# A change to a kernel

A Trainium2 kernel in Tile for eight cores. Each change is traced through the code before it is run; then its result is given, and at the end why.

## The inputs

From the reference program:

~~~python
D_MODEL = 2048
BATCH = 1
SEQ = 256
DEPTH = 1
POOL_WIDTH = D_MODEL // 2
POOL_WINDOWS = (2, 4, 8, 16)
POOL_GROUP = POOL_WIDTH // len(POOL_WINDOWS)
LRU_WIDTH = D_MODEL // 2
LRU_HEADS = 8
LRU_HEAD_DIM = LRU_WIDTH // LRU_HEADS
CONV_WIDTH = 4
LRU_C = 8.0
MIX_WIDTH = POOL_WIDTH + LRU_WIDTH
IN_PROJ_WIDTH = POOL_WIDTH + 2 * LRU_WIDTH
PEER_HEADS = 8
PEER_N_KEYS = 128
PEER_N_EXPERTS = PEER_N_KEYS * PEER_N_KEYS
PEER_D_KEY = 256
PEER_HALF = PEER_D_KEY // 2
PEER_TOPK = 16
PEER_CHUNK = 128
EPS = 1e-6
kernel_name = "hybrid_pool_rglru_peer_block"
_drawn_inputs = setup_float32
def setup_float32(seed: int = 0) -> dict:
    key = jax.random.key(0)
    ks = jax.random.split(key, 24)
    L = DEPTH
    f32 = jnp.float32
    def nrm(k, shape, scale):
        return jax.random.normal(k, shape, f32) * scale
    a0 = jax.random.uniform(ks[12], (L, LRU_WIDTH), f32, 0.9, 0.999) ** (1.0 / LRU_C)
    lru_lambda = jnp.log(a0) - jnp.log1p(-a0)
    return {
        "x": nrm(ks[0], (BATCH, SEQ, D_MODEL), 1.0),
        "norm1_g": 1.0 + nrm(ks[1], (L, D_MODEL), 0.02),
        "w_in": nrm(ks[2], (L, D_MODEL, IN_PROJ_WIDTH), D_MODEL ** -0.5),
        "pool_w": nrm(ks[3], (L, len(POOL_WINDOWS), POOL_GROUP, POOL_GROUP), POOL_GROUP ** -0.5),
        "pool_b": nrm(ks[4], (L, len(POOL_WINDOWS), POOL_GROUP), 0.01),
        "pool_scale": 1.0 + nrm(ks[5], (L, POOL_WIDTH), 0.02),
        "conv_w": nrm(ks[6], (L, CONV_WIDTH, LRU_WIDTH), CONV_WIDTH ** -0.5),
        "conv_b": nrm(ks[7], (L, LRU_WIDTH), 0.01),
        "gate_a_w": nrm(ks[8], (L, LRU_HEADS, LRU_HEAD_DIM, LRU_HEAD_DIM), LRU_HEAD_DIM ** -0.5),
        "gate_a_b": nrm(ks[9], (L, LRU_HEADS, LRU_HEAD_DIM), 0.01),
        "gate_x_w": nrm(ks[10], (L, LRU_HEADS, LRU_HEAD_DIM, LRU_HEAD_DIM), LRU_HEAD_DIM ** -0.5),
        "gate_x_b": nrm(ks[11], (L, LRU_HEADS, LRU_HEAD_DIM), 0.01),
        "lru_lambda": lru_lambda,
        "w_out": nrm(ks[13], (L, MIX_WIDTH, D_MODEL), MIX_WIDTH ** -0.5),
        "norm2_g": 1.0 + nrm(ks[14], (L, D_MODEL), 0.02),
        "peer_wq": nrm(ks[15], (L, D_MODEL, PEER_HEADS * PEER_D_KEY), D_MODEL ** -0.5),
        "peer_keys1": nrm(ks[16], (L, PEER_HEADS, PEER_N_KEYS, PEER_HALF), PEER_HALF ** -0.5),
        "peer_keys2": nrm(ks[17], (L, PEER_HEADS, PEER_N_KEYS, PEER_HALF), PEER_HALF ** -0.5),
        "peer_u": nrm(ks[18], (L, PEER_N_EXPERTS, D_MODEL), D_MODEL ** -0.5),
        "peer_v": nrm(ks[19], (L, PEER_N_EXPERTS, D_MODEL), PEER_HEADS ** -0.5),
        "norm_f_g": 1.0 + nrm(ks[20], (D_MODEL,), 0.02),
    }
def setup_float32(seed=0):
    import zlib
    import numpy as np
    out = dict(_drawn_inputs(seed))
    spreads = {}
    factors = {'pool_b': 4.14,
     'pool_scale': 2.853,
     'gate_a_b': 64.0,
     'gate_x_b': 64.0,
     'norm_f_g': 8.265,
     'conv_b': 4.642,
     'norm2_g': 4.314}
    for name, (base, spread) in spreads.items():
        noise = np.random.default_rng([zlib.crc32(name.encode()), seed]).standard_normal(out[name].shape)
        drawn = base * np.exp(spread * noise) if base else spread * noise
        out[name] = __import__('jax').numpy.asarray(drawn.astype(out[name].dtype))
    for name, factor in factors.items():
        out[name] = (out[name] * factor).astype(out[name].dtype)
    return out
def setup_inputs():
    return {k: jnp.asarray(v).astype(jnp.bfloat16) for k, v in setup_float32(0).items()}
~~~

## The kernel

This version passes the check below.

~~~python
import concourse.bass as bass
from concourse import mybir
from concourse.kernels.custom_comms.operand import DstId, remote_transfer
from concourse.replica_groups import get_hbm_peer
BF = mybir.dt.bfloat16
F32 = mybir.dt.float32
U16 = mybir.dt.uint16
U32 = mybir.dt.uint32
ALU = mybir.AluOpType
ACTF = mybir.ActivationFunctionType
AX = mybir.AxisListType
RANK = ("core_a", "core_b", "hbm")
GROUPS = [list(range(8))]
EPS = 1e-6
NEG = -3.0e38
def input_shard_spec():
    return {
        "x": (None, None, "hbm"),
        "norm1_g": (None, "hbm"),
        "w_in": (None, "hbm", None),
        "pool_w": (None, ("core_a", "core_b"), None, "hbm"),
        "pool_b": (None, ("core_a", "core_b"), "hbm"),
        "pool_scale": (None, RANK),
        "conv_w": (None, None, RANK),
        "conv_b": (None, RANK),
        "gate_a_w": (None, RANK, None, None),
        "gate_a_b": (None, RANK, None),
        "gate_x_w": (None, RANK, None, None),
        "gate_x_b": (None, RANK, None),
        "lru_lambda": (None, RANK),
        "w_out": (None, None, ("hbm", "core_a", "core_b")),
        "peer_wq": (None, None, RANK),
        "peer_keys1": (None, RANK, None, None),
        "peer_keys2": (None, RANK, None, None),
        "peer_u": (None, RANK, None),
    }
def allgather(cc, sem, out, in_, pattern, sizes=None):
    inc = cc.remote_dma_broadcast_einops(out, in_, remote_sem=sem, repeat=pattern, sizes=sizes)
    cc.wait_inc(sem, inc, acquire=[out])
def pair_send(tc, cc, sem, dst, src):
    for arm in tc.SwitchCoreId([mybir.EngineType.Pool], n=128):
        peer = get_hbm_peer(arm.pa)
        cc.remote_dma_fused([
            remote_transfer(dst_ids=[DstId(rid=peer.peer_routing_id, pnc=peer.peer_pid)],
                            dma_engine_mask=peer.peer_dma_mask, remote_sem=sem.sem, src=src, dst=dst)
        ])
    cc.wait_inc(sem, 16, acquire=[dst])
def alltoall(cc, sem, out, in_, pattern, sizes=None):
    inc = cc.remote_dma_broadcast_einops(out, in_, remote_sem=sem, rearrange=pattern, sizes=sizes)
    cc.wait_inc(sem, inc, acquire=[out])
def kernel(tc, ins, outs):
    nc = tc.nc
    ET = mybir.EngineType
    with (
        tc.tile_pool(name="sb", bufs=1) as sb,
        tc.tile_pool(name="ps", bufs=1, space=bass.MemoryType.PSUM) as ps,
    ):
        pid = nc.partition_id()
        with tc.manual_schedule(engines={ET.PE, ET.Activation, ET.DVE, ET.Pool, ET.SP}):
            body(tc, nc, sb, ps, pid, ins, outs)
def body(tc, nc, sb, ps, pid, ins, outs):
    V, S, T, G = nc.vector, nc.scalar, nc.tensor, nc.gpsimd
    def tile(shape, dt, name, tag=None, bufs=None):
        return sb.tile(shape, dt, name=name, tag=tag or name, bufs=bufs)
    def ps_t(shape, dt, name):
        return ps.tile(shape, dt, name=name, tag="T", bufs=2)
    def ps_m(shape, dt, name):
        return ps.tile(shape, dt, name=name, tag="M", bufs=2)
    def ps_a(shape, dt, name):
        return ps.tile(shape, dt, name=name, tag="A", bufs=4)
    def after(inst, mark):
        tc.add_manual_dep(inst, mark.name,
                          mybir.DependencyInfo(mybir.DependencyClass.Sync, mybir.DependencyReason.DATA),
                          reason="paced load")
    marks = tile([128, 4], F32, "marks")
    quad = pid // 2
    side = pid % 2
    other = 1 - side
    x_d = ins["x"][0]
    x = tile([128, 2, 1024], BF, "x", "slotT7")
    for a in range(2):
        (nc.sync, S)[a].dma_start(out=x[:, a], in_=x_d[a * 128 : (a + 1) * 128, :])
    pr1 = tile([8, 128], BF, "pr1")
    pr2 = tile([6, 128], BF, "pr2")
    pr4 = tile([4, 128], BF, "pr4")
    pr3 = tile([32, 128], BF, "pr3")
    S.dma_start(out=pr1[:], in_=ins["norm1_g"][0].rearrange("(k p) -> k p", p=128))
    S.dma_start(out=pr2[0:4], in_=ins["conv_w"][0])
    idf = tile([128, 128], F32, "idf")
    idb = tile([128, 128], BF, "idb")
    G.memset(idf[:], 0.0)
    G.affine_select(out=idf[:], in_=idf[:], compare_op=ALU.not_equal, fill=1.0, base=0,
                    pattern=[[-1, 128]], channel_multiplier=1)
    V.tensor_copy(out=idb[:], in_=idf[:])
    yall = tile([128, 2, 8, 256], BF, "yall", "slotX")
    rx_s = tile([128, 2], F32, "rx_s")
    rx_l = tile([128, 256], F32, "rx_l", "slotT4")
    rx_g = tile([128, 256], BF, "rx_g", "slotT5")
    rx_p = tile([128, 2, 256], BF, "rx_p", "slotT6")
    block_y = tc.collective(replica_groups=GROUPS, sems=6, stream="y",
                            shared_outs=[yall[:], rx_s[:], rx_l[:], rx_g[:], rx_p[:]])
    cc_y = block_y.__enter__()
    wtab = tile([128, 8], F32, "wtab")
    for g in range(4):
        G.memset(wtab[:, 2 * g : 2 * g + 2], float(2 << g))
    wcol = tile([128, 1], F32, "wcol")
    L = tile([128, 13, 256], F32, "L", "slotL")
    val, pm = L[:, 9:11], L[:, 11:13]
    tpos, P = tile([128, 17], F32, "tpos"), tile([128, 2, 256], BF, "P")
    G.iota(tpos[:], pattern=[[1, 17]], base=1, channel_multiplier=0, allow_small_or_imprecise_dtypes=True)
    G.tensor_copy(out=wcol[:], in_=wtab[:, bass.ds(pid, 1)])
    G.iota(val, pattern=[[-128, 2], [1, 256]], base=0, channel_multiplier=-1, allow_small_or_imprecise_dtypes=True)
    V.tensor_scalar(out=tpos[:], in0=tpos[:], scalar1=wcol[:], scalar2=None, op0=ALU.min)
    V.reciprocal(out=tpos[:], in_=tpos[:])
    rw = tpos[:, 16:17]
    V.tensor_scalar(out=tpos[:, 0:16], in0=tpos[:, 0:16], scalar1=wcol[:], scalar2=None, op0=ALU.mult)
    wis = [tile([128, 8, 512], BF, "wi0", "slotB0"), tile([128, 8, 256], BF, "wi1", "slotB1")]
    wi_d = ins["w_in"][0].rearrange("(k p) c -> p k c", p=128)
    gw = tile([128, 2, 128], BF, "gw")
    pw = tile([128, 2, 128], BF, "pw")
    for k in range(0, 8, 4):
        nc.sync.dma_start(out=wis[0][:, k : k + 4, 0:256], in_=wi_d[:, k : k + 4, bass.ds(quad * 256 + 1024, 256)])
    nc.sync.dma_start(out=pr2[4:5], in_=ins["conv_b"][:, :])
    nc.sync.dma_start(out=pr2[5:6], in_=ins["lru_lambda"][:, :])
    nc.sync.dma_start(out=wis[0][:, :, 256:512], in_=wi_d[:, :, bass.ds(quad * 256 + 2048, 256)])
    nc.sync.dma_start(out=gw[:, 0], in_=ins["gate_a_w"][0, 0])
    nc.sync.dma_start(out=gw[:, 1], in_=ins["gate_x_w"][0, 0])
    nc.sync.dma_start(out=pw[:], in_=ins["pool_w"][0, 0].rearrange("(i p) j -> p i j", p=128))
    nc.sync.dma_start(out=wis[1][:], in_=wi_d[:, :, bass.ds(quad * 256, 256)])
    nc.sync.dma_start(out=pr4[0:1], in_=ins["gate_a_b"][0])
    nc.sync.dma_start(out=pr4[1:2], in_=ins["gate_x_b"][0])
    nc.sync.dma_start(out=pr4[2:3], in_=ins["pool_b"][0])
    nc.sync.dma_start(out=pr4[3:4], in_=ins["pool_scale"][:, :])
    keys = tile([128, 2, 128], BF, "keys")
    for i in range(2):
        nc.sync.dma_start(out=keys[:, i], in_=ins[f"peer_keys{i + 1}"][0, 0])
    u_d = ins["peer_u"][0]
    u_st = {}
    def load_u(j, mark=None, cols=(slice(0, 2048),)):
        jp, i = divmod(j, 2)
        if jp not in u_st:
            tag = {3: "slotB0", 4: "slotB1", 7: "slotX"}.get(jp, "slotU")
            u_st[jp] = tile([128, 2, 2048], BF, f"u{jp}", tag, 3 if tag == "slotU" else None)
        for c in cols:
            d = nc.sync.dma_start(out=u_st[jp][:, i, c], in_=u_d[j * 128 : (j + 1) * 128, c])
            if mark is not None:
                after(d.ins, mark)
    wo = tile([128, 16, 256], BF, "wo", "slotO")
    wo_d = ins["w_out"][0].rearrange("(k p) c -> p k c", p=128)
    x_own = tile([128, 2, 256], BF, "x_own")
    nhalf = tile([128, 2], F32, "nhalf")
    G.memset(nhalf[:], -0.5)
    onesf = tile([128, 128], F32, "onesf")
    G.memset(onesf[:], 1.0)
    onesb = tile([128, 128], BF, "onesb")
    G.memset(onesb[:], 1.0)
    epsc = tile([128, 1], F32, "epsc")
    G.memset(epsc[:], EPS)
    def rstd(out, ss_ap):
        S.activation(out=out, in_=ss_ap, func=ACTF.Sqrt, scale=1.0 / 2048, bias=epsc[:])
        V.reciprocal(out=out, in_=out)
    def warm(n, name):
        w = ps_m([128, 128], F32, name)
        for _ in range(n):
            T.matmul(w[:], lhsT=idb[:], rhs=idb[:], start=True, stop=True)
    pc = tile([128, 64], F32, "pc")
    g1c, g2c, gfc = pc[:, 0:16], pc[:, 32:48], pc[:, 48:64]
    cw = [pc[:, 16 + i : 17 + i] for i in range(4)]
    cb, lam, gab, gxb, pb, psc = (pc[:, 20 + i : 21 + i] for i in range(6))
    warm(18, "w0")
    p1 = ps_m([128, 8], BF, "p1")
    T.transpose(p1[:], pr1[:], idb[0:8, 0:8])
    V.tensor_copy(out=pc[:, 0:8], in_=p1[:])
    xg = tile([128, 8, 256], BF, "xg", "slotH", 1)
    ss = tile([128, 2], F32, "ss")
    r1 = tile([128, 2], F32, "r1")
    junk = tile([128, 2, 1024], BF, "junk", "slotO2")
    col = tile([128, 13], F32, "col")
    ab, ey, w1, lw, dd, ls = (col[:, i : i + 1] for i in range(6))
    ls4, nls4, hga, hgx = (col[:, 6 + i : 7 + i] for i in range(4))
    pbs = col[:, 12:13]
    pn = tile([128, 2, 256], F32, "pn", "slotT0")[:]
    G.tensor_scalar(out=pm, in0=val, scalar1=wcol[:], scalar2=rw, op0=ALU.is_lt, op1=ALU.mult)
    for a in range(2):
        S.activation(out=junk[:, a], in_=x[:, a], func=ACTF.Square, accum_out=ss[:, a : a + 1])
    pair_send(tc, cc_y, cc_y.sems[2], rx_s[:], ss[:])
    for a, k0, k1 in ((0, 0, 8), (1, 0, 5), (1, 5, 8)):
        tp = (ps_a if k0 else ps_t)([128, k1 - k0, 128], BF, f"xT{a}{k0}")
        for k in range(k0, k1):
            T.transpose(tp[:, k - k0], x[:, a, k * 128 : (k + 1) * 128], idb[:])
        cols = slice(a * 128, a * 128 + 128)
        if k0 == 0:
            V.tensor_tensor(out=xg[:, 0:k1, cols], in0=tp[:],
                            in1=pc[:, 0:k1].unsqueeze(2).to_broadcast([128, k1, 128]), op=ALU.mult)
        else:
            for k in range(k0, k1):
                S.activation(out=xg[:, k, cols], in_=tp[:, k - k0], func=ACTF.Copy, scale=pc[:, k : k + 1])
    warm(10, "w1")
    p2 = ps_m([128, 6], BF, "p2")
    T.transpose(p2[:], pr2[:], idb[0:6, 0:6])
    V.tensor_copy(out=pc[:, 16:22], in_=p2[:])
    V.tensor_scalar(out=ab, in0=lam, scalar1=-1.0, scalar2=None, op0=ALU.mult)
    V.tensor_tensor(out=ab, in0=ab, in1=lam, op=ALU.min)
    S.activation(out=ey, in_=ab, func=ACTF.Exp)
    V.tensor_scalar(out=w1, in0=ey, scalar1=1.0, scalar2=None, op0=ALU.add)
    S.activation(out=lw, in_=w1, func=ACTF.Ln)
    G.tensor_tensor(out=r1[:], in0=ss[:], in1=rx_s[:], op=ALU.add)
    G.tensor_scalar(out=r1[:], in0=r1[:], scalar1=1.0 / 2048, scalar2=EPS, op0=ALU.mult, op1=ALU.add)
    G.tensor_tensor(out=r1[:], in0=r1[:], in1=nhalf[:], op=ALU.pow)
    rb_ps = ps_m([128, 256], F32, "rb_ps")
    wo_parts = [wo_d[:, 8:16], wo_d[:, 0:8]]
    def in_mm(name, c0, head):
        acc = ps_a([128, 256], F32, name)
        ms = []
        for k in range(8):
            m = T.matmul(acc[:], lhsT=wis[0][:, k, bass.ds(head * 128 + c0, 128)], rhs=xg[:, k],
                         start=k == 0, stop=k == 7)
            ms.append(m)
        return acc, ms
    lru_tx, ms = in_mm("lru_tx", 0, other)
    pay_l = tile([128, 256], F32, "pay_l", "slotT3")
    V.tensor_copy(out=pay_l[:], in_=lru_tx[:])
    pair_send(tc, cc_y, cc_y.sems[3], rx_l[:], pay_l[:])
    d = nc.sync.dma_start(out=wo[:, 8:16], in_=wo_parts[0])
    after(d.ins, ms[7].ins)
    dgs = []
    for a in range(2):
        dg = tile([128, 128], F32, f"dg{a}")
        V.tensor_scalar(out=dg[:], in0=idf[:], scalar1=r1[:, a : a + 1], scalar2=None, op0=ALU.mult)
        dgs.append(dg)
    G.tensor_scalar(out=pn, in0=val, scalar1=0.0, scalar2=None, op0=ALU.is_ge)
    lru_ps, ms = in_mm("lru_ps", 0, side)
    d = nc.sync.dma_start(out=wo[:, 0:8], in_=wo_parts[1])
    after(d.ins, ms[7].ins)
    for a in range(2):
        T.matmul(rb_ps[:, a * 128 : (a + 1) * 128], lhsT=onesf[:], rhs=dgs[a][:], start=True, stop=True)
    rb1 = tile([128, 256], F32, "rb1")
    S.copy(out=rb1[:], in_=rb_ps[:])
    gat_tx, ms = in_mm("gat_tx", 256, other)
    pay_g = tile([128, 256], BF, "pay_g", "slotT2")
    S.copy(out=pay_g[:], in_=gat_tx[:])
    S.activation(out=col[:, 10:11], in_=w1, func=ACTF.Tanh)
    p4 = ps_m([128, 4], BF, "p4")
    T.transpose(p4[:], pr4[:], idb[0:4, 0:4])
    gat_ps, _ = in_mm("gat_ps", 256, side)
    xpad = tile([128, 3 + 256], F32, "xpad")
    V.memset(xpad[:, 0:3], 0.0)
    xc, ta, tx, aa, tn, a2, hs, gg, gs = (L[:, i] for i in range(9))
    load_u(0, ms[7].ins)
    load_u(1)
    nc.sync.dma_start(out=pr3[0:16], in_=ins["norm2_g"][0].rearrange("(k p) -> k p", p=128))
    nc.sync.dma_start(out=pr3[16:32], in_=ins["norm_f_g"][:].rearrange("(k p) -> k p", p=128))
    pair_send(tc, cc_y, cc_y.sems[4], rx_g[:], pay_g[:])
    G.tensor_tensor(out=pm, in0=pm, in1=pn, op=ALU.mult)
    G.tensor_tensor(out=pm[:, 0, 0:16], in0=pm[:, 0, 0:16], in1=tpos[:, 0:16], op=ALU.mult)
    G.tensor_scalar(out=pn, in0=val, scalar1=0.0, scalar2=-1.0, op0=ALU.is_equal, op1=ALU.mult)
    V.tensor_scalar(out=dd, in0=w1, scalar1=-1.0, scalar2=1e-30, op0=ALU.add, op1=ALU.add)
    V.reciprocal(out=dd, in_=dd)
    V.scalar_tensor_tensor(out=lw, in0=lw, scalar=1e-30, in1=dd, op0=ALU.add, op1=ALU.mult)
    V.tensor_tensor(out=lw, in0=lw, in1=ey, op=ALU.mult)
    V.tensor_scalar(out=ls, in0=lam, scalar1=0.0, scalar2=None, op0=ALU.min)
    V.tensor_tensor(out=ls, in0=ls, in1=lw, op=ALU.subtract)
    V.tensor_scalar(out=ls4, in0=ls, scalar1=4.0, scalar2=None, op0=ALU.mult)
    V.tensor_scalar(out=nls4, in0=ls, scalar1=-4.0, scalar2=None, op0=ALU.mult)
    V.tensor_tensor(out=xpad[:, 3:], in0=lru_ps[:], in1=rx_l[:], op=ALU.add)
    V.tensor_tensor(out=xpad[:, 3:], in0=xpad[:, 3:], in1=rb1[:], op=ALU.mult)
    up_ps = [ps_a([128, 256], F32, f"up_ps{a}") for a in range(2)]
    pay_p = tile([128, 2, 256], BF, "pay_p", "slotT1")
    def pool_mm(a, k0, k1):
        for k in range(k0, k1):
            m = T.matmul(up_ps[a][:], lhsT=xg[:, k, a * 128 : (a + 1) * 128], rhs=wis[1][:, k], start=k == 0,
                         stop=k == 7)
        return m
    def pool_pay(a):
        S.activation(out=pay_p[:, a], in_=up_ps[a][:], func=ACTF.Copy, scale=r1[:, a : a + 1])
    pool_mm(0, 0, 8)
    pool_mm(1, 0, 3)
    V.tensor_scalar(out=xc, in0=xpad[:, 0:256], scalar1=cw[0], scalar2=cb, op0=ALU.mult, op1=ALU.add)
    for k in range(1, 4):
        V.scalar_tensor_tensor(out=xc, in0=xpad[:, k : k + 256], scalar=cw[k], in1=xc, op0=ALU.mult, op1=ALU.add)
    V.tensor_copy(out=pc[:, 22:26], in_=p4[:])
    V.tensor_scalar(out=hga, in0=gab, scalar1=0.5, scalar2=None, op0=ALU.mult)
    V.tensor_scalar(out=hgx, in0=gxb, scalar1=0.5, scalar2=None, op0=ALU.mult)
    V.tensor_tensor(out=pbs, in0=pb, in1=psc, op=ALU.mult)
    V.tensor_tensor(out=gg, in0=gat_ps[:], in1=rx_g[:], op=ALU.add)
    V.tensor_tensor(out=gg, in0=gg, in1=rb1[:], op=ALU.mult)
    V.tensor_tensor(out=gs, in0=gg, in1=gg, op=ALU.mult)
    V.tensor_scalar(out=gs, in0=gs, scalar1=0.7978845608028654 * 0.044715, scalar2=0.7978845608028654,
                    op0=ALU.mult, op1=ALU.add)
    V.tensor_tensor(out=gs, in0=gs, in1=gg, op=ALU.mult)
    xcb = tile([128, 256], BF, "xcb")
    S.copy(out=xcb[:], in_=xc)
    ga_ps = ps_m([128, 256], F32, "ga_ps")
    T.matmul(ga_ps[:], lhsT=gw[:, 0], rhs=xcb[:], start=True, stop=True)
    gx_ps = ps_m([128, 256], F32, "gx_ps")
    T.matmul(gx_ps[:], lhsT=gw[:, 1], rhs=xcb[:], start=True, stop=True)
    m = pool_mm(1, 3, 8)
    warm(20, "w4")
    pool_pay(0)
    S.activation(out=ta, in_=ga_ps[:], func=ACTF.Tanh, scale=0.5, bias=hga)
    pool_pay(1)
    pair_send(tc, cc_y, cc_y.sems[5], rx_p[:], pay_p[:])
    wq = tile([128, 16, 256], BF, "wq", "slotQ")
    d = nc.sync.dma_start(out=wq[:], in_=ins["peer_wq"][0].rearrange("(k p) c -> p k c", p=128))
    after(d.ins, m.ins)
    load_u(2)
    G.tensor_tensor(out=P[:], in0=pm, in1=pn, op=ALU.add)
    G.tensor_copy(out=x_own[:], in_=x[:, :, bass.ds(quad * 256, 256)])
    S.activation(out=aa, in_=ta, func=ACTF.Exp, scale=ls4, bias=ls4)
    S.activation(out=tn, in_=ta, func=ACTF.Tanh, scale=nls4, bias=nls4)
    S.activation(out=tx, in_=gx_ps[:], func=ACTF.Tanh, scale=0.5, bias=hgx)
    S.activation(out=gs, in_=gs, func=ACTF.Tanh)
    V.tensor_tensor(out=a2, in0=aa, in1=aa, op=ALU.mult)
    V.scalar_tensor_tensor(out=tn, in0=a2, scalar=1.0, in1=tn, op0=ALU.add, op1=ALU.mult)
    S.activation(out=tn, in_=tn, func=ACTF.Sqrt)
    us = tile([128, 2, 256], BF, "us")
    for a in range(2):
        V.scalar_tensor_tensor(out=us[:, a], in0=up_ps[a][:], scalar=r1[:, a : a + 1], in1=rx_p[:, a],
                               op0=ALU.mult, op1=ALU.add)
    V.scalar_tensor_tensor(out=tx, in0=tx, scalar=1.0, in1=xc, op0=ALU.add, op1=ALU.mult)
    V.scalar_tensor_tensor(out=gg, in0=gs, scalar=1.0, in1=gg, op0=ALU.add, op1=ALU.mult)
    dps = ps_m([128, 2, 256], F32, "dps")
    for i in range(2):
        for a in range(2):
            T.matmul(dps[:, i], lhsT=us[:, a, i * 128 : (i + 1) * 128], rhs=P[:, a], start=a == 0, stop=a == 1)
    dT = tile([128, 2, 256], BF, "dT")
    S.copy(out=dT[:], in_=dps[:])
    V.tensor_tensor(out=tx, in0=tn, in1=tx, op=ALU.mult)
    V.tensor_tensor_scan(out=hs, data0=aa, data1=tx, initial=0.0, op0=ALU.mult, op1=ALU.add)
    yl = tile([128, 256], BF, "yl")
    V.scalar_tensor_tensor(out=yl[:], in0=gg, scalar=0.25, in1=hs, op0=ALU.mult, op1=ALU.mult)
    warm(5, "w5")
    yp_ps = ps_m([128, 256], F32, "yp_ps")
    for i in range(2):
        T.matmul(yp_ps[:], lhsT=pw[:, i], rhs=dT[:, i], start=i == 0, stop=i == 1)
    yp = tile([128, 256], BF, "yp")
    S.activation(out=yp[:], in_=yp_ps[:], func=ACTF.Identity, scale=psc, bias=pbs)
    allgather(cc_y, cc_y.sems[0], yall[:, 1], yl[:], "R p f -> S p R f")
    allgather(cc_y, cc_y.sems[1], yall[:, 0], yp[:], "R p f -> S p R f")
    block_y.__exit__(None, None, None)
    m = G.memset(marks[:, 0:1], 0.0)
    load_u(3, m.ins)
    hall = tile([128, 8, 2, 256], BF, "hall", "slotH", 1)
    hres = tile([128, 8, 2, 2, 16], BF, "hres")
    SR = tile([128, 8, 256], BF, "SR")
    SR1 = tile([128, 2, 8, 128], BF, "SR1")
    rts = [tile([128, 3, 16], F32, f"rt{a}") for a in range(2)]
    block_m = tc.collective(replica_groups=GROUPS, sems=8, stream="m",
                            shared_outs=[hall[:], hres[:], SR[:], SR1[:], rts[0][:], rts[1][:]])
    cc_m = block_m.__enter__()
    m = G.memset(marks[:, 0:1], 0.0)
    load_u(4, m.ins)
    iota128 = tile([128, 128], BF, "iota128")
    G.iota(iota128[:], pattern=[[1, 128]], base=0, channel_multiplier=0, allow_small_or_imprecise_dtypes=True)
    iotaE = tile([128, 128], BF, "iotaE")
    G.iota(iotaE[:], pattern=[[8, 2], [16, 8], [1, 8]], base=0, channel_multiplier=0,
           allow_small_or_imprecise_dtypes=True)
    iotap = tile([128, 1], F32, "iotap")
    G.iota(iotap[:], pattern=[[0, 1]], base=0, channel_multiplier=1, allow_small_or_imprecise_dtypes=True)
    blk = tile([128, 128], F32, "blk")
    G.memset(blk[:], 0.0)
    G.affine_select(out=blk[:], in_=blk[:], compare_op=ALU.is_gt, fill=1.0, base=1 - 16,
                    pattern=[[-16, 8], [0, 16]], channel_multiplier=1)
    G.affine_select(out=blk[:], in_=blk[:], compare_op=ALU.is_ge, fill=0.0, base=0,
                    pattern=[[-16, 8], [0, 16]], channel_multiplier=1)
    p3 = ps_m([128, 32], BF, "p3")
    T.transpose(p3[:], pr3[:], idb[0:32, 0:32])
    V.tensor_copy(out=pc[:, 32:64], in_=p3[:])
    g2own = tile([128, 2], F32, "g2own")
    V.tensor_copy(out=g2own[:], in_=g2c[:, bass.ds(side * 8 + quad * 2, 2)])
    uTs = {}
    def make_uT_half(j, h, eng):
        jp, i2 = divmod(j, 2)
        if i2 == 0 and h == 0:
            uTs[jp] = tile([128, 2, 16, 128], BF, f"uT{jp}", f"slotT{jp}")
        tp = ps_t([128, 8, 128], BF, f"uTp{j}_{h}")
        for i in range(8):
            k = h * 8 + i
            T.transpose(tp[:, i], u_st[jp][:, i2, k * 128 : (k + 1) * 128], idb[:])
        dst = uTs[jp][:, i2, h * 8 : h * 8 + 8]
        if eng == "V":
            V.tensor_copy(out=dst, in_=tp[:])
        else:
            S.copy(out=dst, in_=tp[:])
    def make_uT(j, eng):
        for h in range(2):
            make_uT_half(j, h, eng[h])
    make_uT(0, "VS")
    make_uT_half(1, 0, "V")
    h_ps = [ps_a([128, 256], F32, f"h_ps{j}") for j in range(2)]
    for c in (1, 0):
        for j in range(2):
            for r in range(8):
                T.matmul(h_ps[j][:], lhsT=wo[:, c * 8 + r, j * 128 : (j + 1) * 128], rhs=yall[:, c, r],
                         start=c == 1 and r == 0, stop=c == 0 and r == 7)
            if c == 1:
                for a in range(2):
                    T.matmul(h_ps[j][:, a * 128 : (a + 1) * 128], lhsT=x_own[:, a, j * 128 : (j + 1) * 128],
                             rhs=idb[:], start=False, stop=False)
    hown = tile([128, 2, 256], BF, "hown")
    hpay = tile([128, 2, 256], BF, "hpay")
    for j in range(2):
        V.tensor_scalar(out=hpay[:, j], in0=h_ps[j][:], scalar1=g2own[:, j : j + 1], scalar2=None, op0=ALU.mult)
        S.copy(out=hown[:, j], in_=h_ps[j][:])
    for j in range(2):
        allgather(cc_m, cc_m.sems[7 * j], hall[:, :, j], hpay[:, j], "R p f -> S p R f")
    m = G.memset(marks[:, 1:2], 0.0)
    load_u(5, m.ins)
    for j in range(6, 14):
        load_u(j)
    def send_hres():
        alltoall(cc_m, cc_m.sems[1], hres[:], hown[:], "R p j (a S t) -> S p R j a t", sizes=dict(a=2, t=16))
    kT_ps = ps_m([128, 2, 128], BF, "kT_ps")
    for i in range(2):
        T.transpose(kT_ps[:, i], keys[:, i], idb[:])
    kT = tile([128, 2, 128], BF, "kT")
    V.tensor_copy(out=kT[:], in_=kT_ps[:])
    make_uT_half(1, 1, "S")
    make_uT(2, "SV")
    def block_of(r):
        return r % 2 * 4 + r // 2
    def owner_of(c):
        return c % 4 * 2 + c // 4
    qT = tile([128, 2, 256], BF, "qT")
    q_ps = [ps_a([128, 256], F32, f"q_ps{i}") for i in range(2)]
    for j in range(2):
        for i in range(2):
            for r in range(8):
                T.matmul(q_ps[i][:], lhsT=wq[:, 2 * block_of(r) + j, i * 128 : (i + 1) * 128], rhs=hall[:, r, j],
                         start=j == 0 and r == 0, stop=j == 1 and r == 7)
    for i in range(2):
        S.copy(out=qT[:, i], in_=q_ps[i][:])
    scs = []
    for a in range(2):
        s_ps = ps_a([128, 2, 128], F32, f"s_ps{a}")
        for i in range(2):
            T.matmul(s_ps[:, i], lhsT=qT[:, i, a * 128 : (a + 1) * 128], rhs=kT[:, i], start=True, stop=True)
        sc = tile([128, 2, 128], F32, f"sc{a}")
        S.copy(out=sc[:], in_=s_ps[:])
        scs.append(sc)
    SSb = tile([128, 2, 2048], BF, "SSb", "slotL")
    SS = SSb[:, 0:1].rearrange("p x (s j a t) -> p x s j a t", s=8, j=8, a=2)
    SS1 = SSb[:, 1].rearrange("p (x s j t) -> p x s j t", x=2, s=8, j=8)
    sa_ps = {}
    def stage_a(j, part=None, kh=None):
        jp, i2 = divmod(j, 2)
        n0, n1 = (0, 256) if part is None else (part * 128, part * 128 + 128)
        if kh != 1:
            sa_ps[j] = ps_a([128, n1 - n0], F32, f"sa{j}_{part}")
        sa = sa_ps[j][:]
        for k in range(16) if kh is None else range(kh * 8, kh * 8 + 8):
            T.matmul(sa, lhsT=uTs[jp][:, i2, k], rhs=hall[:, owner_of(k // 2), k % 2, n0:n1], start=k == 0, stop=k == 15)
        if kh == 0:
            return
        if part is None:
            dst = SS[:, 0, :, j].rearrange("p s a t -> p a s t")
            src = sa.rearrange("p (a s t) -> p a s t", a=2, s=8)
        else:
            dst = SS1[:, part, :, j - 8]
            src = sa.rearrange("p (s t) -> p s t", s=8)
        S.copy(out=dst, in_=src)
    def exchange_s(part=None):
        if part is None:
            alltoall(cc_m, cc_m.sems[2], SR[:], SS[:, 0].rearrange("p s j a t -> p s (j a t)"), "R p S f -> S p R f")
        else:
            alltoall(cc_m, cc_m.sems[3 + part], SR1[:, part], SS1[:, part].rearrange("p s j t -> p s (j t)"),
                     "R p S f -> S p R f")
    iota16 = iota128[:, 0:16]
    I3s = []
    def topk(a):
        sc = scs[a]
        v16 = tile([128, 2, 16], F32, f"v16{a}", "v16", 2)
        ix = tile([128, 2, 16], U16, f"ix{a}", "ix", 2)
        for i in range(2):
            tmp = tile([128, 128], F32, f"mr{a}{i}", "mr", 2)
            V.max(out=v16[:, i, 0:8], in_=sc[:, i])
            V.match_replace(out=tmp[:], in_to_replace=v16[:, i, 0:8], in_values=sc[:, i], imm_value=NEG)
            V.max(out=v16[:, i, 8:16], in_=tmp[:])
            V.max_index(out=ix[:, i, 0:8], in_max=v16[:, i, 0:8], in_values=sc[:, i])
            V.max_index(out=ix[:, i, 8:16], in_max=v16[:, i, 8:16], in_values=tmp[:])
        ixb = tile([128, 2, 16], BF, f"ixb{a}", "ixb", 2)
        V.tensor_copy(out=ixb[:], in_=ix[:])
        cand = tile([128, 16, 16], F32, f"cand{a}", "cand", 1)
        V.tensor_tensor(out=cand[:], in0=v16[:, 0].unsqueeze(2).to_broadcast([128, 16, 16]),
                        in1=v16[:, 1].unsqueeze(1).to_broadcast([128, 16, 16]), op=ALU.add)
        tv = tile([128, 16], F32, f"tv{a}", "tv", 2)
        pos = tile([128, 16], U16, f"pos{a}", "pos", 2)
        cf = cand[:].rearrange("p a b -> p (a b)")
        tmp2 = tile([128, 256], F32, f"mc{a}", "mc", 1)
        V.max(out=tv[:, 0:8], in_=cf)
        V.match_replace(out=tmp2[:], in_to_replace=tv[:, 0:8], in_values=cf, imm_value=NEG)
        V.max(out=tv[:, 8:16], in_=tmp2[:])
        V.max_index(out=pos[:, 0:8], in_max=tv[:, 0:8], in_values=cf)
        V.max_index(out=pos[:, 8:16], in_max=tv[:, 8:16], in_values=tmp2[:])
        pab = tile([128, 2, 16], U16, f"pab{a}", "pab", 2)
        V.tensor_scalar(out=pab[:, 0], in0=pos[:], scalar1=4, scalar2=None, op0=ALU.logical_shift_right)
        V.tensor_scalar(out=pab[:, 1], in0=pos[:], scalar1=15, scalar2=None, op0=ALU.bitwise_and)
        pabf = tile([128, 2, 16], BF, f"pabf{a}", "pabf", 2)
        V.tensor_copy(out=pabf[:], in_=pab[:])
        eq = tile([128, 2, 16, 16], BF, f"eq{a}", "eq", 1)
        V.tensor_tensor(out=eq[:], in0=pabf[:].unsqueeze(3).to_broadcast([128, 2, 16, 16]),
                        in1=iota16.unsqueeze(1).unsqueeze(1).to_broadcast([128, 2, 16, 16]), op=ALU.is_equal)
        V.tensor_tensor(out=eq[:], in0=eq[:], in1=ixb[:].unsqueeze(2).to_broadcast([128, 2, 16, 16]), op=ALU.mult)
        I3 = tile([128, 3, 16], F32, f"I3{a}", "I3", 2)
        V.tensor_reduce(out=I3[:, 0:2], in_=eq[:], axis=AX.X, op=ALU.add)
        V.tensor_scalar(out=I3[:, 2], in0=tv[:], scalar1=tv[:, 0:1], scalar2=None, op0=ALU.subtract)
        I3s.append(I3)
    idxu = tile([128, 2, 16], U32, "idxu")
    i2b = tile([128, 2, 16], BF, "i2b")
    i1b = tile([128, 2, 16], BF, "i1b")
    def send_routes(a):
        pt_ps = ps_m([16, 3, 128], F32, f"pt_ps{a}")
        for c in range(3):
            last = T.transpose(pt_ps[:, c], I3s[a][:, c], idf[:])
        pay = tile([16, 3, 128], F32, f"pay{a}", "pay", 2)
        S.copy(out=pay[:], in_=pt_ps[:])
        alltoall(cc_m, cc_m.sems[5 + a], rts[a][:], pay[:], "R k c (S t) -> S (R k) c t", sizes=dict(t=16))
        return last
    def decode_routes(a):
        rt = rts[a]
        ti = tile([128, 16], F32, f"ti{a}")
        G.tensor_scalar(out=ti[:], in0=rt[:, 0], scalar1=128.0, scalar2=None, op0=ALU.mult)
        G.tensor_tensor(out=ti[:], in0=ti[:], in1=rt[:, 1], op=ALU.add)
        G.tensor_copy(out=idxu[:, a], in_=ti[:])
        G.tensor_copy(out=i2b[:, a], in_=rt[:, 1])
        G.tensor_copy(out=i1b[:, a], in_=rt[:, 0])
    O2 = tile([128, 32, 128], BF, "O2", "slotO2")
    i2f = i2b[:].rearrange("p a t -> p (a t)")
    def one_hots(g):
        bp = ps_m([128, 4, 128], F32, f"bp{g}")
        for i in range(4):
            t = g * 4 + i
            T.matmul(bp[:, i], lhsT=i2f[:, t : t + 1].to_broadcast([128, 128]), rhs=idb[:], start=True, stop=True)
        V.tensor_scalar(out=O2[:, g * 4 : g * 4 + 4], in0=bp[:], scalar1=iotap[:], scalar2=None, op0=ALU.is_equal)
    O1 = tile([128, 2, 16, 128], BF, "O1", "slotB0")
    def one_hots1(a):
        V.tensor_tensor(out=O1[:, a], in0=i1b[:, a].unsqueeze(2).to_broadcast([128, 16, 128]),
                        in1=iotaE[:].unsqueeze(1).to_broadcast([128, 16, 128]), op=ALU.is_equal)
    selh = tile([128, 2, 4, 8], F32, "selh")
    def extract(half, g):
        e_ps = ps_a([128, 8, 64], F32, f"e_ps{half}{g}")
        for i in range(8):
            if half == 0:
                sv = SR[:].rearrange("p c (j t) -> p (c j) t", j=8)[:, :, g * 8 + i]
            else:
                sv = SR1[:, g // 2].rearrange("p c (j t) -> p (c j) t", j=8)[:, :, (g % 2) * 8 + i]
            T.matmul(e_ps[:, i], lhsT=O2[:, g * 8 + i], rhs=sv, start=True, stop=True)
        pr = tile([128, 8, 64], F32, f"pr{half}{g}", "pr", 1)
        V.tensor_tensor(out=pr[:], in0=e_ps[:],
                        in1=O1[:, g // 2, (g % 2) * 8 : (g % 2) * 8 + 8, half * 64 : half * 64 + 64], op=ALU.mult)
        V.tensor_reduce(out=selh[:, half, g], in_=pr[:], axis=AX.X, op=ALU.add)
    v_d = ins["peer_v"][0]
    vslots = ["slotO", "slotQ", "slotT0", "slotU", "slotT1", "slotT2", "slotB1", "slotT3", "slotU", "slotU", "slotX"]
    vslots += ["slotT4", "slotT5", "slotT6", "slotT7", "slotO"]
    vts = []
    def gather(n, halves=(0, 1)):
        if n == len(vts):
            tag = vslots[n]
            vts.append(tile([128, 2, 2048], BF, f"v{n}", tag, 3 if tag == "slotU" else None))
        vt = vts[n]
        for i in halves:
            a, t = divmod(n * 2 + i, 16)
            G.indirect_dma_start(out=vt[:, i], out_offset=None, in_=v_d,
                                 in_offset=bass.IndirectOffsetOnAxis(ap=idxu[:, a, t : t + 1], axis=0))
    rb2 = tile([128, 2, 16], F32, "rb2")
    sqh = tile([128, 16, 32], BF, "sqh", "sqf")
    hresn = tile([128, 2, 4, 2, 32], BF, "hresn")
    def norm2_squares():
        for b in range(2):
            S.copy(out=hresn[:, b], in_=hres[:].rearrange("p (q b) j a t -> p b q j (a t)", b=2)[:, b])
        S.activation(out=sqh[:], in_=hres[:].rearrange("p r j a t -> p (r j) (a t)"), func=ACTF.Square)
    def norm2():
        n_ps = ps_m([128, 32], F32, "n_ps")
        for c in range(16):
            T.matmul(n_ps[:], lhsT=onesb[:], rhs=sqh[:, c], start=c == 0, stop=c == 15)
        rstd(rb2[:].rearrange("p a t -> p (a t)"), n_ps[:])
    gate = tile([128, 2, 16], F32, "gate")
    def softmax_exp():
        for a in range(2):
            V.tensor_tensor(out=gate[:, a], in0=rts[a][:, 2], in1=rb2[:, a], op=ALU.mult)
        S.activation(out=gate[:], in_=gate[:], func=ACTF.Exp)
    def softmax():
        z_ps = ps_m([128, 2, 16], F32, "z_ps")
        T.matmul(z_ps[:], lhsT=blk[:], rhs=gate[:], start=True, stop=True)
        rz = tile([128, 2, 16], F32, "rz")
        V.reciprocal(out=rz[:], in_=z_ps[:])
        V.tensor_tensor(out=gate[:], in0=gate[:], in1=rz[:], op=ALU.mult)
    sel = tile([128, 4, 8], F32, "sel")
    wb = tile([128, 4, 8], BF, "wb")
    wbt = wb[:].rearrange("p g t -> p (g t)")
    rb2g = rb2[:].rearrange("p a (g t) -> p (a g) t", g=2)
    gateg = gate[:].rearrange("p a (g t) -> p (a g) t", g=2)
    def weights(g):
        V.tensor_tensor(out=sel[:, g], in0=selh[:, 0, g], in1=selh[:, 1, g], op=ALU.add)
        V.tensor_tensor(out=sel[:, g], in0=sel[:, g], in1=rb2g[:, g], op=ALU.mult)
        S.activation(out=sel[:, g], in_=sel[:, g], func=ACTF.Gelu_apprx_tanh)
        V.tensor_tensor(out=wb[:, g], in0=sel[:, g], in1=gateg[:, g], op=ALU.mult)
    od = outs[0][0].rearrange("(a r t) (c f) -> a t c r f", a=2, r=8, f=256)
    o_pss = {}
    hresf = hresn[:].rearrange("p b q j t -> p (b q j) t")
    def mix(g0, n, t0, t1):
        if g0 not in o_pss:
            o_pss[g0] = ps_a([128, 16, n], F32, f"o_ps{g0}")
        o_ps = o_pss[g0]
        for t in range(t0, t1):
            m, i = divmod(t, 2)
            for c in range(16):
                T.matmul(o_ps[:, c, t - g0 : t - g0 + 1], lhsT=vts[m][:, i, c * 128 : (c + 1) * 128],
                         rhs=wbt[:, t : t + 1], start=True, stop=True)
    fst = {}
    def finish_a(g0, n, last=False):
        y = tile([128, 16, n], F32, f"y{g0}")
        V.tensor_tensor(out=y[:], in0=o_pss[g0][:], in1=hresf[:, :, g0 : g0 + n], op=ALU.add)
        sqf = tile([128, 16, n], F32, f"sqf{g0}", "sqf")
        if last:
            V.tensor_tensor(out=sqf[:], in0=y[:], in1=y[:], op=ALU.mult)
        else:
            S.activation(out=sqf[:], in_=y[:], func=ACTF.Square)
        yo = tile([128, 2, n, 8], BF, f"yo{g0}")
        sr = tile([128, n], F32, f"sr{g0}")
        V.tensor_reduce(out=sr[:], in_=sqf[:].rearrange("p c t -> p t c"), axis=AX.X, op=ALU.add)
        s8 = tile([128, n, 8], F32, f"s8{g0}")
        V.tensor_copy(out=s8[:], in_=sr[:].unsqueeze(2).to_broadcast([128, n, 8]))
        V.tensor_tensor(out=yo[:].rearrange("p i t c -> p c i t"), in0=y[:].rearrange("p (c i) t -> p c i t", i=2),
                        in1=gfc.rearrange("p (c i) -> p c i", i=2).unsqueeze(3).to_broadcast([128, 8, 2, n]),
                        op=ALU.mult)
        fst[g0] = (s8, yo)
    def finish_b(g0, n):
        s8, yo = fst[g0]
        f_ps = ps_m([n * 8, 1], F32, f"f_ps{g0}")
        T.matmul(f_ps[:], lhsT=s8[:].rearrange("p t c -> p (t c)"), rhs=onesf[:, 0:1], start=True, stop=True)
        yt_ps = ps_t([n * 8, 2, 128], BF, f"yt_ps{g0}")
        for i in range(2):
            T.transpose(yt_ps[:, i], yo[:, i].rearrange("p t c -> p (t c)"), idb[:])
        rf = tile([128, 1], F32, f"rf{g0}")
        S.activation(out=rf[0 : n * 8], in_=f_ps[:], func=ACTF.Sqrt, scale=1.0 / 2048, bias=epsc[0 : n * 8])
        fst["last"] = V.reciprocal(out=rf[0 : n * 8], in_=rf[0 : n * 8])
        yt = tile([n * 8, 256], BF, f"yt{g0}")
        V.tensor_scalar(out=yt[:], in0=yt_ps[:].rearrange("p i d -> p (i d)"), scalar1=rf[0 : n * 8], scalar2=None,
                        op0=ALU.mult)
        fst[g0] = yt
    def fin_of(g0, n):
        p0 = g0 % 16 * 8
        return fins[p0 : p0 + n * 8, g0 // 16]
    def finish_c(g0, n, slot):
        allgather(cc_f, cc_f.sems[slot], fin_of(g0, n), fst[g0][:], "R p f -> S p R f")
    def store(g0, n, mark=None):
        a, t0 = divmod(g0, 16)
        d = nc.sync.dma_start(out=od[a, t0 : t0 + n].rearrange("t c r f -> (t c) r f"), in_=fin_of(g0, n))
        if mark is not None:
            after(d.ins, mark)
    def step(j, lead, eng="SS", part=None, halves=(0, 1)):
        for kh in halves:
            if lead is not None:
                make_uT_half(lead, kh, eng[kh])
            stage_a(j, part, kh)
    topk(0)
    topk(1)
    step(0, None)
    step(1, 3)
    step(2, 4)
    m = send_routes(0)
    load_u(14, m.ins)
    load_u(15)
    decode_routes(0)
    step(3, 5)
    gather(0)
    send_hres()
    gather(1)
    gather(2)
    step(4, 6)
    step(5, 7, halves=(0,))
    send_routes(1)
    step(5, 7, halves=(1,))
    gather(3)
    decode_routes(1)
    one_hots1(0)
    one_hots(0)
    one_hots(1)
    step(6, 8)
    one_hots(2)
    one_hots(3)
    one_hots1(1)
    gather(4)
    step(7, 9)
    gather(5)
    exchange_s()
    for n in range(6, 8):
        gather(n)
    step(8, 10, "SS", 0)
    one_hots(4)
    step(9, 11, "SS", 0)
    one_hots(5)
    step(10, 12, "SS", 0)
    one_hots(6)
    step(11, 13, "SS", 0)
    one_hots(7)
    step(12, 14, "SS", 0, halves=(0,))
    extract(0, 0)
    norm2_squares()
    step(12, 14, "SS", 0, halves=(1,))
    extract(0, 1)
    step(13, 15, "SS", 0)
    norm2()
    softmax_exp()
    extract(0, 2)
    step(14, None, "SS", 0)
    extract(0, 3)
    step(15, None, "SS", 0)
    softmax()
    gather(8)
    gather(9)
    exchange_s(0)
    S.activation(out=col[:, 10:11], in_=col[:, 10:11], func=ACTF.Gelu_apprx_tanh)
    gather(10)
    for j in range(8, 16):
        step(j, None, None, 1)
        if j == 13:
            extract(1, 0)
            weights(0)
        if j == 14:
            extract(1, 1)
            weights(1)
    gather(11)
    gather(12, (0,))
    exchange_s(1)
    gather(12, (1,))
    mix(0, 16, 0, 2)
    gather(13)
    gather(14)
    gather(15)
    mix(0, 16, 2, 10)
    extract(1, 2)
    weights(2)
    extract(1, 3)
    weights(3)
    S.activation(out=col[:, 11:12], in_=epsc[:], func=ACTF.Sqrt)
    mix(0, 16, 10, 16)
    block_m.__exit__(None, None, None)
    fins = tile([128, 2, 8, 256], BF, "fins", "slotL")
    block_f = tc.collective(replica_groups=GROUPS, sems=5, shared_outs=[fins[:]], stream="f")
    cc_f = block_f.__enter__()
    finish_a(0, 16)
    mix(16, 8, 16, 24)
    finish_b(0, 16)
    for i in range(2):
        allgather(cc_f, cc_f.sems[i * 4], fins[i * 64 : i * 64 + 64, 0], fst[0][i * 64 : i * 64 + 64],
                  "R p f -> S p R f")
    store(0, 8)
    store(8, 8)
    finish_a(16, 8)
    mix(24, 6, 24, 29)
    finish_b(16, 8)
    finish_c(16, 8, 1)
    mix(24, 6, 29, 30)
    finish_a(24, 6, True)
    mix(30, 2, 30, 31)
    finish_b(24, 6)
    finish_c(24, 6, 2)
    mix(30, 2, 31, 32)
    finish_a(30, 2, True)
    finish_b(30, 2)
    finish_c(30, 2, 3)
    store(16, 8, fst["last"].ins)
    store(24, 6)
    store(30, 2)
    block_f.__exit__(None, None, None)
~~~

## The check

Each version is built for the chip and then run in the instruction-level simulator with its race detector on. The run must end, and the outputs must be finite and agree with the reference within bounds. A version can fail by a data race, a semaphore race, a deadlock, NaN or inf, wrong values, a read of memory that it has not written, or a refusal by the build. The simulator fills memory that was never written with NaN and refuses most reads of bytes that still belong to an earlier tile. Tile gives a tile its slot at its first write; tiles of one tag take their slots in the order in which the code first writes them, while other ready work may be reordered; a deadlock over slots is found when the kernel is built. The race detector takes semaphore waits and drains, with what follows from them, as order. Queue order serves between TensorE's matmuls and transposes, except in the row-tile case below; on another engine it does not order a compute instruction's write after an earlier compute instruction's read, whatever the distance. It also counts as data races, when nothing orders them, two engines on one PSUM bank and 32-partition quadrant, reads included; two matmuls from different row tiles of one tiling mode into one bank and quadrant; and two Pool instructions in which different Q7 cores both read or both write the same 16 partitions, the cores being counted from each operand's start partition. A wait on an engine's compute instruction covers its earlier compute instructions. Most reads of SBUF or PSUM bytes last written under another tensor's name are refused, padding included.

## Change 1, to the kernel above

~~~diff
--- before.py
+++ after.py
@@ -619,16 +619,14 @@
         yo = tile([128, 2, n, 8], BF, f"yo{g0}")
         sr = tile([128, n], F32, f"sr{g0}")
         V.tensor_reduce(out=sr[:], in_=sqf[:].rearrange("p c t -> p t c"), axis=AX.X, op=ALU.add)
-        s8 = tile([128, n, 8], F32, f"s8{g0}")
-        V.tensor_copy(out=s8[:], in_=sr[:].unsqueeze(2).to_broadcast([128, n, 8]))
         V.tensor_tensor(out=yo[:].rearrange("p i t c -> p c i t"), in0=y[:].rearrange("p (c i) t -> p c i t", i=2),
                         in1=gfc.rearrange("p (c i) -> p c i", i=2).unsqueeze(3).to_broadcast([128, 8, 2, n]),
                         op=ALU.mult)
-        fst[g0] = (s8, yo)
+        fst[g0] = (sr, yo)
     def finish_b(g0, n):
-        s8, yo = fst[g0]
+        sr, yo = fst[g0]
         f_ps = ps_m([n * 8, 1], F32, f"f_ps{g0}")
-        T.matmul(f_ps[:], lhsT=s8[:].rearrange("p t c -> p (t c)"), rhs=onesf[:, 0:1], start=True, stop=True)
+        T.matmul(f_ps[:], lhsT=sr[:].unsqueeze(2).to_broadcast([128, n, 8]), rhs=onesf[:, 0:1], start=True, stop=True)
         yt_ps = ps_t([n * 8, 2, 128], BF, f"yt_ps{g0}")
         for i in range(2):
             T.transpose(yt_ps[:, i], yo[:, i].rearrange("p t c -> p (t c)"), idb[:])
@@ -742,23 +740,23 @@
     cc_f = block_f.__enter__()
     finish_a(0, 16)
     mix(16, 8, 16, 24)
+    finish_a(16, 8)
+    mix(24, 6, 24, 26)
     finish_b(0, 16)
     for i in range(2):
         allgather(cc_f, cc_f.sems[i * 4], fins[i * 64 : i * 64 + 64, 0], fst[0][i * 64 : i * 64 + 64],
                   "R p f -> S p R f")
     store(0, 8)
     store(8, 8)
-    finish_a(16, 8)
-    mix(24, 6, 24, 29)
+    mix(24, 6, 26, 29)
     finish_b(16, 8)
     finish_c(16, 8, 1)
     mix(24, 6, 29, 30)
     finish_a(24, 6, True)
-    mix(30, 2, 30, 31)
+    mix(30, 2, 30, 32)
+    finish_a(30, 2, True)
     finish_b(24, 6)
     finish_c(24, 6, 2)
-    mix(30, 2, 31, 32)
-    finish_a(30, 2, True)
     finish_b(30, 2)
     finish_c(30, 2, 3)
     store(16, 8, fst["last"].ins)
~~~

### Trace

1. Hunks in order.
 - Hunk 1, `finish_a`: removes tile `s8` [128,n,8] F32 and its V copy. `fst[g0]` now holds `(sr, yo)`.
 - Hunk 1, `finish_b`: the stationary operand of the `f_ps` matmul becomes `sr[:].unsqueeze(2).to_broadcast([128, n, 8])`. PSUM tags M (`f_ps`) and T (`yt_ps`) are untouched.
 - Hunk 2: `finish_a(16, 8)` and `mix(24, 6, 24, 26)` move in front of `finish_b(0, 16)`, and the rest of that mix becomes `mix(24, 6, 26, 29)`.
 - Hunk 2, tail: `mix(30, 2, 30, 32)` becomes one call, and `finish_a(30, 2, True)` moves in front of `finish_b(24, 6)`. Touched: tag A (4 slots), tag `sqf` (1 slot), keys of `fst`, the order on T, V and S.

2. Values of the new operand. The old `s8` held sr[p,t] at column t*8+c, for c in 0..7. The new pattern has step 1 count n, then step 0 count 8, so column t*8+c is again sr[p,t].
 - For n=16 that is 128 columns, for n=8 64, for n=6 48, for n=2 16. `f_ps` has n*8 partitions and one column each time.
 - The contraction runs over 128 partitions against `onesf[:, 0:1]`, so each output is the same sum of squares. The values agree.

3. Is the operand legal for TensorE? Both operands are F32 in SBUF, and dim 0 steps one row over 128 partitions. The Trainium skill's SBUF page says an operand is a start address with step and count pairs, later dims being element steps along the partition.
 - A step of 0 in a stationary operand already occurs in `lhsT=i2f[:, t : t + 1].to_broadcast([128, 128])`, though there it is BF and two-dimensional.
 - New here are F32 and three dims. The old operand was flattened by `rearrange("p t c -> p (t c)")`; a broadcast with steps 1 and 0 cannot merge into one step. Whether the builder compares the free size or the rank of `lhsT` is not in the printed lines. The total free count, 128 for n=16, equals the partitions of `f_ps`, and multi-dim operands appear on the moving side (`rhs=gate[:]`, [128,2,16]). A small risk stays.

4. Who writes `sr` before T reads it? `V.tensor_reduce(out=sr[:], ...)` writes all n columns under the name `sr{g0}`. Each g0 has its own tag, so nothing reuses the bytes. The dependence V to T now rests on the reduce, and Tile tracks it by the tile. No other reader of `s8` remains: `finish_b` unpacks `sr, yo`.

5. Keys of `fst`. `finish_a(16)` sets key 16 while key 0 still holds its pair; `finish_b(0)` then replaces key 0 by `yt`, and the allgather slices `fst[0]` after that. Likewise `finish_a(30)` sets key 30, `finish_b(24)` replaces key 24, `finish_c(24)` reads it. `fst["last"]` is set last by `finish_b(30)`, before `store(16, 8, fst["last"].ins)`. Correct objects throughout.

6. Loop cover of the mixes. Columns 24..25, 26..28, 29 for g0=24 give all six; 30 and 31 for g0=30 give both. `o_ps[:, c, t - g0 ...]` runs 0..5 and 0..1. vts 12 to 15 are all gathered beforehand, and `weights(3)` fills wb columns 24..31 before any of these. Each matmul has start and stop set and its own column, so nothing accumulates that a bit clear could spoil.

7. Could tag A deadlock? First writes near the end are o_ps0, e_ps12, e_ps13, o_ps16, o_ps24, o_ps30. o_ps24 takes e_ps12's slot, released by the V multiply of `extract(1, 2)`, which comes before the V add of `finish_a(0, 16)` that releases o_ps0's. That multiply needs nothing behind `mix(24,6,24,26)` on T, so T's `mix(24,6,24,26)` waits on something not behind it. o_ps30 takes e_ps13's slot, whose V multiply also comes before `finish_a(0, 16)`. No cycle.

8. Could S, V and T wait in a circle after the move? S: square 0, square 16, sqrt of `f_ps0`. V: add 0, reduce 0, yo 0, add 16, reduce 16, yo 16, reciprocal 0. T: mix16, mix24 (2 columns), f_ps0, yt_ps0. Add 16 needs mix16; square 16 needs add 16; reduce 16 needs square 16; sqrt 0 needs f_ps0, which needs reduce 0. Every edge points forward. At the tail, add 30 on V needs mix30, which T issues before the f_ps24 matmul. f_ps24 reuses f_ps0's slot after S read it, and yt_ps24 follows V's read of yt_ps0. All are forward.

9. Does the single `sqf` slot race now that producers sit closer? sqf16 is written by S: its square reads y16, and the V add of y16 follows reduce 0 on V, so a wait on that add covers the reduce.
 - sqf30 is a V write after V's reduce of sqf24, and queue order alone is not enough there. Its multiply reads y30, just written by V; the dependence wait Tile gives for that add covers the earlier reduce. The same holds for sqf24 after reduce 16. Ordered.

10. PSUM collisions. V reads o_ps16 in `finish_a(16)` while T writes o_ps24: two live tiles, two banks. V reads o_ps24 only after column 29 is written, by the tile dependence, while T writes o_ps30 elsewhere. No shared bank.

11. Collective order. On `cc_f` the sems come as 0, 4, 1, 2, 3 before and after, each used once, and the stores on `nc.sync` keep their order. Hoisting V and S work ahead of `finish_b(0)` delays the first allgather but adds no wait by Pool on a later instruction. Unaffected.

12. Weighing: values, slots, waits and banks hold on every traced path. The riskiest new access is the F32 stride-0 three-dim `lhsT`; its shape is closed by `f_ps = ps_m([n * 8, 1], ...)` matching n*8 columns, and its data by the `tensor_reduce` into `sr`. A builder refusal of the rank is the only notable remaining way to fail. The forecast is a pass.

Verdict before the run: it passes the check (chance of passing: 83 in 100).

### Result

The version was refused by the build.

~~~text
AssertionError: matmul: the stationary operand (lhsT) lowers to [[16, 128], [1, 16], [0, 8]], which must be a [K, M] pattern with exactly one free dimension (got 3 dims including the partition dim); slice or rearrange lhsT so its free dims merge (the compiler back end: "RHS AP can only have one free dimension")
~~~

## Why change 1 failed

Another version passed the same check. Against the failing version:

~~~diff
--- before.py
+++ after.py
@@ -619,14 +619,16 @@
         yo = tile([128, 2, n, 8], BF, f"yo{g0}")
         sr = tile([128, n], F32, f"sr{g0}")
         V.tensor_reduce(out=sr[:], in_=sqf[:].rearrange("p c t -> p t c"), axis=AX.X, op=ALU.add)
+        s8 = tile([128, n, 8], F32, f"s8{g0}")
+        V.tensor_copy(out=s8[:], in_=sr[:].unsqueeze(2).to_broadcast([128, n, 8]))
         V.tensor_tensor(out=yo[:].rearrange("p i t c -> p c i t"), in0=y[:].rearrange("p (c i) t -> p c i t", i=2),
                         in1=gfc.rearrange("p (c i) -> p c i", i=2).unsqueeze(3).to_broadcast([128, 8, 2, n]),
                         op=ALU.mult)
-        fst[g0] = (sr, yo)
+        fst[g0] = (s8, yo)
     def finish_b(g0, n):
-        sr, yo = fst[g0]
+        s8, yo = fst[g0]
         f_ps = ps_m([n * 8, 1], F32, f"f_ps{g0}")
-        T.matmul(f_ps[:], lhsT=sr[:].unsqueeze(2).to_broadcast([128, n, 8]), rhs=onesf[:, 0:1], start=True, stop=True)
+        T.matmul(f_ps[:], lhsT=s8[:].rearrange("p t c -> p (t c)"), rhs=onesf[:, 0:1], start=True, stop=True)
         yt_ps = ps_t([n * 8, 2, 128], BF, f"yt_ps{g0}")
         for i in range(2):
             T.transpose(yt_ps[:, i], yo[:, i].rearrange("p t c -> p (t c)"), idb[:])
~~~

The refusal comes from one operand in `finish_b`: `lhsT=sr[:].unsqueeze(2).to_broadcast([128, n, 8])`. For n=16, `sr` has a row of 16 elements, so the pattern lowers to `[[16, 128], [1, 16], [0, 8]]`: the partition dim, 16 elements at step 1, then 8 repeats at step 0. To merge the two free dims, the outer step would have to equal the inner count times the inner step, 8 × 0 = 0; it is 1. Two free dims therefore remain.

The rule that decides the case is in the message: lhsT "must be a [K, M] pattern with exactly one free dimension". That the 128 columns match `f_ps` does not help, since the rule counts dims and not elements. n=16 is the first call, `finish_b(0, 16)`. The calls with n=8, 6 and 2 have the same form (not run past the first).

The repair brings back `s8`. `V.tensor_copy(out=s8[:], ...)` writes the repeats into memory, and `s8[:].rearrange("p t c -> p (t c)")` is contiguous, steps 8 and 1, which merge into one free dim of 128. This cures the operand. The moved calls around `finish_a` and `mix` are not part of the repair and stand in the passing version.

On a chip. The build refuses this version, so no program exists and nothing reaches a chip.

The trace in hindsight. Step 3 reached the right place and then let it go. It found that steps 1 and 0 "cannot merge into one step", but took the matching free count of 128 and the multi-dim moving operand `rhs=gate[:]` as comfort. That example, [128,2,16], is contiguous and merges into one dim, so it shows no operand with two unmerged free dims; it is also a moving operand, and the message's rule is about the stationary one. Step 12 then said the shape was "closed" by `ps_m([n * 8, 1], ...)`, which fixes a size and not a rank.

The printed code offered a sign: the stationary operands there each have one free dim or merge into one. The stride-0 one, `i2f[:, t : t + 1].to_broadcast([128, 128])`, has a single free dim, and the old line flattened `s8` after a copy made for that purpose. The one-dim rule itself is not in the skill pages given; the message states it.

Step 9's wording that a V wait covers sqf24's reader was not tested by the failing run; the moved order passes in the other version.

To carry over. When a copy that materialises a broadcast is dropped and the broadcast view becomes a matmul's `lhsT`, write out its [step, count] pairs and check that the free dims merge into one; an equal element count is not enough.
